# A change to a kernel

A Trainium2 kernel in raw Bass for eight cores. Each change is traced through the code before it is run; then its result is given, and at the end why.

## The inputs

From the reference program:

~~~python
D_MODEL = 1024
BATCH = 1
SEQ = 512
DEPTH = 1
DEC_BATCH = 8
DEC_SEQ = 1
PAST_LEN = 512
PAGE_SIZE = 128
HEAD_DIM = 64
HEADS_PER_GROUP = 4
DIL_GROUPS = ((128, 1), (512, 4), (2048, 16))
N_ATT_GROUPS = len(DIL_GROUPS)
ATT_WIDTH = N_ATT_GROUPS * HEADS_PER_GROUP * HEAD_DIM
ATT_OUT = HEADS_PER_GROUP * HEAD_DIM
QBLOCK = 128
POOL_WINDOWS = (2, 4, 8, 16)
N_POOL_GROUPS = len(POOL_WINDOWS)
POOL_WIDTH = D_MODEL // 2
POOL_GROUP = POOL_WIDTH // N_POOL_GROUPS
POOL_BUF = max(POOL_WINDOWS) - 1
SSM_WIDTH = D_MODEL // 2
SSM_GROUP_CH = 16
SSM_GROUPS = SSM_WIDTH // SSM_GROUP_CH
SSM_STATE = 64
N_BRANCH = 3
IN_COLS = 3 * ATT_WIDTH + POOL_WIDTH + SSM_WIDTH + N_BRANCH * D_MODEL
SPLIT_POINTS = (ATT_WIDTH, 2 * ATT_WIDTH, 3 * ATT_WIDTH,
                3 * ATT_WIDTH + POOL_WIDTH, 3 * ATT_WIDTH + POOL_WIDTH + SSM_WIDTH)
D_FF = ((8 * D_MODEL + 3 * 256 - 1) // (3 * 256)) * 256
ALPHA = (2 * DEPTH) ** 0.25
BETA = (8 * DEPTH) ** -0.25
LN_EPS = 1e-5
~~~

The reference program's inputs, by name, type and shape, before any split over the cores:

~~~text
x_prompt: float32 [1, 512, 1024]
x_sample: float32 [8, 1, 1024]
cache_k_w128: float32 [1, 8, 128, 4, 64]
cache_v_w128: float32 [1, 8, 128, 4, 64]
cache_k_w512: float32 [1, 8, 512, 4, 64]
cache_v_w512: float32 [1, 8, 512, 4, 64]
cache_k_w2048: float32 [1, 8, 512, 4, 64]
cache_v_w2048: float32 [1, 8, 512, 4, 64]
state_pool: float32 [1, 8, 15, 512]
state_ssm_re: float32 [1, 8, 32, 64]
state_ssm_im: float32 [1, 8, 32, 64]
w_in: float32 [1, 1024, 6400]
pool_w: float32 [1, 4, 128, 128]
pool_scale: float32 [1, 512]
ssm_lambda_re: float32 [1, 32, 64]
ssm_lambda_im: float32 [1, 32, 64]
ssm_b_re: float32 [1, 32, 64, 16]
ssm_b_im: float32 [1, 32, 64, 16]
ssm_c_re: float32 [1, 32, 16, 64]
ssm_c_im: float32 [1, 32, 16, 64]
ssm_d: float32 [1, 512]
ssm_log_step: float32 [1, 32]
ssm_w_glu: float32 [1, 512, 512]
w_br_att: float32 [1, 256, 1024]
w_br_pool: float32 [1, 512, 1024]
w_br_ssm: float32 [1, 512, 1024]
w_out: float32 [1, 1024, 1024]
ln1_g: float32 [1, 1024]
ln1_b: float32 [1, 1024]
ffn_w_gate: float32 [1, 1024, 2816]
ffn_w_up: float32 [1, 1024, 2816]
ffn_w_down: float32 [1, 2816, 1024]
ln2_g: float32 [1, 1024]
ln2_b: float32 [1, 1024]
~~~

## The kernel

This version passes the check below. Parts that the changes do not touch are left out, as marked.

~~~python
import math
from contextlib import ExitStack
import numpy as np
import concourse.bass as bass
from concourse import mybir
F32 = mybir.dt.float32
I32 = mybir.dt.int32
ALU = mybir.AluOpType
ACT = mybir.ActivationFunctionType
AX = mybir.AxisListType
P = 128
CORES = 8
# ... lines 13 to 15 left out
FF = 2816
# ... lines 17 to 39 left out
HALF_COLS, QUART = D // 2, D // 4
# ... lines 41 to 45 left out
TILES = 4
QUAD = P // TILES
KORDER = (0, 4, 1, 5, 2, 6, 3, 7)
FFW = 512
N_FF = -(-FF // FFW)
def group_table():
# ... lines 52 to 64 left out
        out += [(name, KD, [(win, COL_GATE + D * b + P * o) for o in range(8)])]
    for name, w, k in (("BP", "w_br_pool", 4), ("GLU", "ssm_w_glu", 4), ("BA", "w_br_att", 2), ("BS", "w_br_ssm", 4), ("OUT", "w_out", KD)):
        out += [(name, k, [(w, P * o) for o in range(4 if name == "GLU" else 8)])]
    for i in range(N_FF - 1):
        out += [(f"FF{i}", KD, [(w, FFW * i + P * q) for q in range(4) for w in ("ffn_w_gate", "ffn_w_up")])]
    out += [(f"FF{N_FF - 1}", KD, [(w, FFW * (N_FF - 1) + P * h) for h in range(2) for w in ("ffn_w_gate", "ffn_w_up")])]
    out += [("DN", KF, [("ffn_w_down", P * o) for o in range(8)])]
    return out
GROUPS = group_table()
INDEX = {name: n for n, (name, _, _) in enumerate(GROUPS)}
BLOCKS_OF = {name: k * len(panels) for name, k, panels in GROUPS}
FIRST = {}
for _name, _, _ in GROUPS:
    FIRST[_name] = sum(BLOCKS_OF[n] for n in FIRST)
N_BLOCKS = sum(BLOCKS_OF.values())
CHUNK = 16
N_CHUNKS = N_BLOCKS // CHUNK
assert N_BLOCKS % CHUNK == 0
IN_HALVES = ("Q", "KV2", "GLU")
ROWS = {name: (k, len(panels)) for name, k, panels in GROUPS
        if name in ("GA", "GP", "GS", "BP", "BS", "BA", "OUT", "DN") or name[:2] == "FF"}
TAKEN = {f"FF{i}": 6 for i in range(N_FF)}
TAKEN["DN"] = 18
def k_order(name):
    return KORDER if name == "OUT" or name[:2] == "FF" else tuple(range(ROWS[name][0]))
PANELS, PANEL_OF_CHUNK, TILED_CHUNK, LAST_TILED = {}, {}, {}, {}
TAKEN_CHUNK, LAST_TAKEN = {}, {}
_whole = _halves = 0
for _name, _k, _panels in GROUPS:
    if _name in ROWS:
        assert FIRST[_name] % CHUNK == 0 and BLOCKS_OF[_name] % CHUNK == 0
        for _c in range(FIRST[_name] // CHUNK, (FIRST[_name] + BLOCKS_OF[_name]) // CHUNK):
# ... lines 97 to 103 stand in the diff
            for _b in range(_k):
                PANEL_OF_CHUNK[(FIRST[_name] + _j * _k + _b) // CHUNK] = (_whole, _halves)
        PANELS[_name] = (0, _halves) if _name in IN_HALVES else (_whole, 0)
VEC = {}
for _name, _n in (("ln1_g", 8), ("ln1_b", 8), ("ln2_g", 8), ("ln2_b", 8), ("pool_scale", 4), ("ssm_d", 4), ("lam_re", 16),
                  ("lam_im", 16), ("log_step", 16), ("h0_re", 16), ("h0_im", 16), ("rfix", 8)):
    _at = sum(s.stop - s.start for s in VEC.values())
    VEC[_name] = slice(_at, _at + _n)
N_VEC = sum(s.stop - s.start for s in VEC.values())
IDLE = {"start": 6, "m": 4, "x1": 4}
AFTER = {"K00": [("bt", 0)], "Q": [("v", 0), ("bt", 1)], "K01": [("v", 1)], "K1": [("bt", 2)], "V1": [("v", 2)], "V00": [("bt", 3)],
         "KV2": [("v", 3)], "V01": [("vtok",)], "POOL": [("scores", 0)]}
INSIDE = {("GA", 3): [("scores", 1)], ("GA", 7): [("turn", 0)], ("GP", 3): [("turn", 1), ("dscores",)], ("GP", 7): [("y",)],
# ... lines 117 to 123 stand in the diff
    for i in range(N_CHUNKS):
        if i in starts:
            free = list(range(n, n + starts[i])) + free
            n += starts[i]
        slots.append(free.pop(0))
        free.append(slots[-1])
    return slots
def build(nc, io):
    ctx = ExitStack()
    with ctx:
        place = [((nc.sbuf_base + 31) // 32) * 32]
        def region(size):
            where = place[0]
            place[0] += (size + 31) // 32 * 32
            return where
        def at(name, shape, dt=F32, offset=None):
            where = region(4 * int(np.prod(shape[1:]))) if offset is None else offset
            return nc.alloc_sbuf_tensor_at(name, shape, dt, offset=where)
        class Area:
            def __init__(self, size):
                self.start, self.next, self.end = region(size), 0, size
            def at(self, name, shape, dt=F32):
                t = at(name, shape, dt, self.start + self.next)
                self.next += (4 * int(np.prod(shape[1:])) + 31) // 32 * 32
                assert self.next <= self.end, (name, self.next)
                return t
        class Over:
            def __init__(self, start, end):
                self.next, self.end = start, end
            def at(self, name, shape):
                t = at(name, shape, F32, self.next)
                self.next += (4 * int(np.prod(shape[1:])) + 31) // 32 * 32
                assert self.next <= self.end, (name, self.next)
                return t
        ring_slots = [at(f"ring{n}", [P, CHUNK * P]) for n in range(RING0)]
        vec = at("vec", [P, N_VEC])
        ones = at("ones", [P, P])
# ... lines 161 to 163 left out
        rstat = at("rstat", [P, 2, TILES, 6])
# ... lines 165 to 169 left out
        mask = at("mask", [P, 2, TILES])
# ... lines 171 to 184 left out
        def ring_area(name, where):
            ring_places.extend(where + 4 * CHUNK * P * n for n in range(AREAS[name][1]))
# ... lines 187 to 192 left out
        early = Area(49 * 1024)
        ring_area("early", early.start)
        tail = Over(early.start + 4 * CHUNK * P * AREAS["early"][1], early.start + early.end)
        g2, b2 = tail.at("g2", [P, WIDE]), tail.at("b2", [P, WIDE])
        ring_slots += [nc.alloc_sbuf_tensor_at(f"ring{RING0 + n}", [P, CHUNK * P], F32, offset=where) for n, where in enumerate(ring_places)]
        par = early.at("par", [P, 34, PAIRS])
        bb = early.at("bb", [P, 2, PAIRS, 16])
        t1 = early.at("t1", [P, 1024])
        t2 = early.at("t2", [P, 1024])
        rot = early.at("rot", [P, 6, 2, PAIRS])
        e = early.at("e", [P, 2, PAIRS, OWN])
        bps = [early.at(f"bp{n}", [P, 2, 4, 16, CH]) for n in range(2)]
        bt = early.at("bt", [P, 2, 4, P])
        ust = [early.at(f"ust{n}", [P, 8, T]) for n in range(4)]
        vsb = early.at("vsb", [P, 4, 2 * T])
        wrot = early.at("wrot", [P, 2, 4, OWN])
        grot = early.at("grot", [P, 2, 4, OWN])
        decay = early.at("decay", [P, 4, OWN])
        hd = early.at("hd", [P, 2, PAIRS])
# ... lines 212 to 232 left out
        late = Over(att.start, att.start + att.end)
# ... lines 234 to 239 left out
        acc = late.at("acc", [P, 2, 2 * HALF_COLS])
# ... lines 241 to 245 left out
        def sem(name):
            if name not in sems:
                sems[name] = ctx.enter_context(nc.semaphore(name))
            return sems[name]
        panel_done, half_done = sem("panel_done"), [sem("half_done0"), sem("half_done1")]
        drained = [sem("drained0"), sem("drained1")]
        tile_done = [sem(f"tile_done{q}") for q in range(TILES)]
        def wait_tiles(engine, n):
            for q in range(TILES):
                engine.wait_ge(tile_done[q], n)
# ... lines 256 to 262 left out
        def wait_group(engine, name):
            if name in ROWS:
                wait_tiles(engine, LAST_TILED[name])
# ... lines 266 to 271 left out
        def bank(name, n=0):
            return ps[:, 2 * slot_of(name) + n, :]
        def narrow(name, panels, width=T, first=0):
            return bank(name)[:, first:first + panels * width].rearrange("p (o t) -> p o t", o=panels)
        def both_banks(name, width=WIDE):
            return ps[:, 2 * slot_of(name):2 * slot_of(name) + 2, :].rearrange("p b c -> p (b c)")[:, 0:width]
        slots = chunk_slots()
        users = {}
        for i, n in enumerate(slots):
            users.setdefault(n, []).append(i)
        own = x_own[:, :, 0, :]
        def ff_part(name, up):
            if name == f"FF{N_FF - 1}":
                both = ps[:, 2 * slot_of(name):2 * slot_of(name) + 2, 0:2 * P]
                return both[:, :, P * up:P * up + P]
            return both_banks(name).rearrange("p (a s c) -> p a s c", a=3, s=2)[:, :, up, :]
        block = ctx.enter_context(nc.Block())
        @block.sync
        def _(sp):
            def weights(i):
                turn = users[slots[i]].index(i)
                if turn:
                    before = users[slots[i]][turn - 1]
                    if before in TILED_CHUNK:
                        wait_tiles(sp, TILED_CHUNK[before])
                        if before in TAKEN_CHUNK:
                            sp.wait_ge(sem("taken_done"), TAKEN_CHUNK[before])
                    else:
                        wait_panels(sp, PANEL_OF_CHUNK[before])
                elif i == AREAS["u"][0]:
                    for ct in range(4):
                        sp.wait_ge(sem(f"stacked{ct}"), 16 * 8)
                elif i == AREAS["x"][0]:
                    wait_group(sp, "V01")
                    sp.wait_ge(sem("xbar_done"), 1)
# ... lines 307 to 312 stand in the diff
            def stack(ct):
                wait_drained(sp, f"U{ct}")
                sp.wait_ge(sem("stack_zeros"), 1)
# ... lines 316 to 323 stand in the diff
            for i in range(1, RING0):
                weights(i)
            stack(0)
            stack(1)
            weights(7)
            stack(2)
            stack(3)
            for i in range(8, N_CHUNKS):
                weights(i)
            for n in range(3):
                sp.wait_ge(sem("y_done"), n + 1)
                if n == 0:
                    sp.dma_start(io["out_yd"], yout[QUAD - 1::QUAD, HALF_COLS:]).then_inc(sem("y_sent"), 16)
                else:
                    part = slice(QUART * (n - 1), QUART * n)
                    sp.dma_start(io["out_y"][:, part], yout[:, part]).then_inc(sem("y_sent"), 16)
            sp.wait_ge(sem("y_sent"), 48)
        @block.gpsimd
        def _(pool):
            count = [0]
            tt = nc.gpsimd.tensor_tensor
            def link(ins):
                count[0] += 1
                ins.then_inc(sem("pool_seq"), 1)
                pool.wait_ge(sem("pool_seq"), count[0])
            nc.gpsimd.memset(ones[:, :], 1.0)
            nc.gpsimd.memset(small[:, 0:1], EPS)
# ... lines 351 to 357 stand in the diff
            wait_drained(pool, "V01")
            wait_drained(pool, "KV2")
            for g, (k, v, c) in enumerate(((k0, v0, SEQ), (k1, v1, 2 * OWN), (k2, v2, OWN))):
                nc.gpsimd.tensor_copy(kc[:, :, DK + g:DK + g + 1], k[:, :, c:c + 1])
                link(nc.gpsimd.tensor_copy(vd[:, :, g:g + 1], v[:, :, c:c + 1]))
            for h in range(HEADS):
                r = slice(64 * (h % 2), 64 * (h % 2) + 64)
                ins = nc.gpsimd.tensor_copy(qbd[r, :, h // 2, h:h + 1],
                                            q_t[r, :, OWN:T].rearrange("p (g c) o -> p g c o", c=2)[:, :, h // 2, :])
                if h < HEADS - 1:
                    link(ins)
            ins.then_inc(sem("dec_ready"), 1)
            pool.wait_ge(sem("dec_ready"), 1)
            for n, tiles in enumerate(((k0, k1, k2), (v0, v1, v2))):
                for g, (t, c) in enumerate(zip(tiles, (OWN0, OWN, 0))):
                    ins = nc.gpsimd.tensor_copy((k_out, v_out)[n][:, 2 * g:2 * g + 2, :], t[:, :, c:c + T])
                ins.then_inc(sem("kv_packed"), 1)
        @block.tensor
        def _(pe):
            mm = nc.tensor.matmul
            def tr(out, in_):
                n = in_.partition_size()
                return nc.tensor.transpose(out, in_, ident[0:n, 0:n])
            def moves(name, j, k):
                if name[0] == "U" or name[:2] in ("K0", "V0"):
                    return [(x[:, k, 0:SPLIT], bank(name)[:, 0:SPLIT]), (x[:, k, SPLIT:COLS], bank(name, 1)[:, 0:COLS - SPLIT])]
                if name in ("K1", "V1"):
                    return [(x[:, k, PARTNER0:COLS], bank(name)[:, W1 * j:W1 * j + W1])]
                if name == "POOL":
                    out = bank(name, j // 2)[:, 2 * T * (j % 2):2 * T * (j % 2) + 2 * T]
                    return [(x_own[:, k, 0:j + 2:j + 1, :], out.rearrange("p (n t) -> p n t", n=2))]
                col = gel[:, k, :] if name == "GLU" else own[:, k, :]
                return [(col, bank(name)[:, T * j:T * j + T])]
            def start_group(name):
                n = INDEX[name]
                if n >= 2:
                    pe.wait_ge(drained[n % 2], n // 2)
            def gemm(name, blocks, panels):
                start_group(name)
                for j in range(panels):
# ... lines 398 to 409 stand in the diff
                            for g in range(2):
                                r = slice(64 * g, 64 * g + 64)
                                ins = mm(out[r], w[:, r], col, start=k == 0, stop=k == blocks - 1)
                                if k == blocks - 1:
                                    ins.then_inc(half_done[g], 1)
                            continue
                        for col, out in moves(name, j, k):
                            ins = mm(out, w, col, start=k == 0, stop=k == blocks - 1, skip_group_check=name == "POOL")
                    if name == "POOL":
                        ins = mm(moves(name, j, 0)[0][1][:, 1, :], spool[:, P * j:P * j + P], sel[:, j, :], start=False, stop=True,
                                 skip_group_check=True)
                    if name not in IN_HALVES:
                        ins.then_inc(panel_done, 1)
            def tiled(name):
                start_group(name)
                blocks, panels = ROWS[name]
                n = P * panels
                half = n // 2
                dec = QUART
                src = {"BP": yp, "BS": ys, "BA": ya, "OUT": m_t, "DN": f_t}.get(name, x1_t if name[:2] == "FF" else own)
                seeded = name in ("OUT", "DN")
                if seeded:
                    pe.wait_ge(sem("eye_done"), 1)
                    residual(name, own if name == "OUT" else x1_t)
                order = k_order(name)
                taken = TAKEN.get(name, 0)
                for i, k in enumerate(order):
                    b = FIRST[name] + i * panels
                    c = b // CHUNK
                    if b % CHUNK == 0:
                        pe.wait_ge(sem(f"chunk_in{slots[c]}"), 16 * (users[slots[c]].index(c) + 1))
                    if name == "OUT" and i % 4 == 0:
                        pe.wait_ge(sem("mt_act"), 1)
                        pe.wait_ge(sem("mt_dve"), i // 4 + 1)
                    if name == "FF0" and i % 2 == 0:
# ... lines 445 to 452 stand in the diff
                    used = (b + panels) % CHUNK == 0
                    for q in range(TILES):
                        h, g = q // 2, q % 2
                        ins = mm(bank(name)[QUAD * q:QUAD * q + QUAD, 0:half], src[:, k, QUAD * g:QUAD * g + QUAD],
                                 w[:, half * h:half * h + half], start=first, stop=last, skip_group_check=seeded)
                        if used and i < taken:
                            ins.then_inc(tile_done[q], 1)
                    at_ = [half * (q // 2) if name == f"FF{N_FF - 1}" else dec * q for q in range(TILES)]
# ... lines 461 to 476 stand in the diff
                        q = 2 * (k // 4) + g
                        mm(bank(name)[QUAD * q:QUAD * q + QUAD, P * (k % 4):P * (k % 4) + P], src[:, k, QUAD * g:QUAD * g + QUAD], eye2[:, :],
                           start=k % 4 == 0, stop=False, skip_group_check=True)
                for k in range(KD):
                    q = k // 2
                    mm(bank(name, 1)[QUAD * q:QUAD * q + QUAD, P * (k % 2):P * (k % 2) + P], src[:, k, T - QUAD:T], eye2[:, :],
                       start=k % 2 == 0, stop=False, skip_group_check=True)
            def turn_m():
                pe.wait_ge(sem("m_done"), 1)
                for b in range(2):
                    ins = tr(ps[:, 5, P * b:P * b + P], m[:, HALF_COLS + P * b:HALF_COLS + P * b + P])
                ins.then_inc(sem("m_turned"), 1)
                for n, c in enumerate((4, 6)):
                    pe.wait_ge(sem("m_done"), n + 2)
                    for b in range(2):
                        ins = tr(ps[:, c, P * b:P * b + P], m[:, 2 * P * n + P * b:2 * P * n + P * b + P])
                    ins.then_inc(sem("m_turned"), 1)
            def turn_x():
                pe.wait_ge(sem("xh_done"), 1)
                for b in range(2):
                    ins = tr(ps[:, 5, P * b:P * b + P], xh[:, HALF_COLS + P * b:HALF_COLS + P * b + P])
                ins.then_inc(sem("x_turned"), 1)
                pe.wait_ge(sem("xh_done"), 2)
                for b, c in ((0, 4), (1, 6)):
                    tr(ps[:, c, 0:P], xh[:, P * b:P * b + P]).then_inc(sem("x_turned"), 1)
                wait_drained(pe, "OUT")
                tr(ps[:, 7, 0:P], xh[:, 2 * P:3 * P]).then_inc(sem("x_turned"), 1)
                pe.wait_ge(sem("x1_dve"), 1)
                tr(ps[:, 5, 0:P], xh[:, 3 * P:4 * P]).then_inc(sem("x_turned"), 1)
            def turn_f(i):
                wait_drained(pe, f"FF{i}")
                if i >= 2:
                    pe.wait_ge(sem("ft_done"), i - 1)
                c = 6 + i % 2
                for b in range(3 if i < N_FF - 1 else 2):
                    ins = tr(ps[:, c, P * b:P * b + P], fo[:, i % 2, P * b:P * b + P])
                ins.then_inc(sem("f_turned"), 1)
            def stats(n):
                pe.wait_ge(sem("same_in"), 32)
                pe.wait_ge(sem("stat_done"), n + 1)
                for kind, groups in ((0, 2), (1, TILES)):
                    ins = mm(ps[:, 5, 256 + 32 * kind:256 + 32 * kind + 6 * groups], same[:, kind, :],
# ... lines 519 to 529 left out
            def state_in(ct):
# ... lines 531 to 534 left out
                for q in range(4):
                    for n in range(2):
                        c = 2 * T * (q % 2) + T * n
                        for g in range(2):
                            r = slice(E * g, E * g + E)
                            ins = mm(ps[r, 4 + q // 2, c:c + T], bt[:, n, q, r], ust[ct][:, 2 * q + g, :], start=True, stop=True)
# ... lines 541 to 554 left out
            def scores(hc):
# ... lines 556 to 561 left out
                for h in range(2):
                    r = slice(64 * h, 64 * h + 64)
                    mm(ps[r, 7, 0:SEQ], q_t[r, hc, 0:OWN], k0[r, hc, 0:SEQ], start=True, stop=True)
                    mm(ps[r, 6, 0:2 * OWN], q_t[r, 2 + hc, 0:OWN], k1[r, hc, 0:2 * OWN], start=True, stop=True)
                    ins = mm(ps[r, 6, 2 * OWN:3 * OWN], q_t[r, 4 + hc, 0:OWN], k2[r, hc, 0:OWN], start=True, stop=True)
# ... lines 567 to 577 left out
            def decode_scores():
# ... lines 579 to 582 left out
                for g in range(N_GROUPS):
                    for c, n in ((c0, DKEYS[g]), (DK + g, 1)):
                        for hc in range(2):
                            ins = mm(ps[0:HEADS, 6, c:c + n], qbd[:, g, hc, :], kc[:, hc, c:c + n], start=hc == 0, stop=hc == 1)
                    c0 += DKEYS[g]
                ins.then_inc(sem("ds_formed"), 1)
            def decode_turn():
# ... lines 590 to 593 left out
                for hc in range(2):
                    ins = mm(ps[32:32 + N_GROUPS, 7, P + P * hc:2 * P + P * hc], vd[:, hc, :], ident[:, :], start=True, stop=True)
                ins.then_inc(sem("dp_turned"), 1)
            def ssm_out():
                pe.wait_ge(sem("dmax_done"), 1)
                pe.wait_ge(sem("h_done"), 4)
                for ct in range(4):
                    for n in range(2):
                        for q in range(4):
                            ins = mm(ps[32 * q:32 * q + 32, 6, T * ct:T * ct + T], cw[:, n, 4 * ct + q, :], hst[:, ct, n, q, :],
# ... lines 604 to 606 left out
            def att_out():
# ... lines 608 to 610 left out
                for hc in range(2):
                    for kt in range(6):
                        n = OWN if kt == 5 else P
                        for h in range(2):
                            r = slice(64 * h, 64 * h + 64)
                            mm(ps[r, 4, T * hc:T * hc + OWN], v_tok[0:n, kt, P * hc + 64 * h:P * hc + 64 * h + 64],
                               pt[0:n, hc, P * kt + 64 * h:P * kt + 64 * h + 64], start=kt == 0, stop=kt == 5)
                    for kt in range(3):
                        n = P if kt < 2 else DCOLS - 2 * P
                        for h in range(2):
                            r = slice(64 * h, 64 * h + 64)
                            ins = mm(ps[r, 4, T * hc + OWN:T * hc + T], cv[0:n, kt, P * hc + 64 * h:P * hc + 64 * h + 64],
# ... lines 623 to 625 left out
            def pool_map():
# ... lines 627 to 629 left out
                for g in range(4):
                    ins = mm(ps[:, 5, T * g:T * g + T], poolw[:, g, :], diff[:, g, :], start=True, stop=True)
                ins.then_inc(sem("pm_formed"), 1)
            def keep_warm(n):
                pe.wait_ge(sem("ones_set"), 1)
                for _ in range(n):
                    mm(ps[:, 6, 0:4 * T], ones[:, :], x_own[:, 0, 0:4, :].rearrange("p g t -> p (g t)"), start=True, stop=True)
            def warm_up():
                pe.wait_ge(sem("ones_set"), 1)
                for _ in range(IDLE["start"]):
                    mm(ps[:, 6, 0:P], ones[:, :], ones[:, :], start=True, stop=True)
            todo = {"bt": turn_b, "v": state_in, "vtok": vtok, "scores": scores, "turn": turn, "dscores": decode_scores,
                    "dturn": decode_turn, "y": ssm_out, "pv": att_out, "pm": pool_map}
            needs = {"Q": [("own_done", 1)], "POOL": [("xbar_done", 1), ("const_in", 32)], "BP": [("yp_done", 1)], "GLU": [("gel_done", 1)],
                     "BA": [("ya_done", 1)], "BS": [("ys_done", 1)]}
            warm_up()
            for name, blocks, panels in GROUPS:
                for s, v in needs.get(name, []):
                    pe.wait_ge(sem(s), v)
                if name in ROWS:
                    if name == "FF0":
                        stats(0)
                        keep_warm(IDLE["x1"])
                        turn_x()
                    tiled(name)
                    if name == "BS":
                        keep_warm(IDLE["m"])
                        turn_m()
                    if name[:2] == "FF" and name != "FF0":
                        turn_f(int(name[2:]) - 1)
                else:
                    gemm(name, blocks, len(panels))
                for s in AFTER.get(name, []):
                    todo[s[0]](*s[1:])
            stats(1)
        @block.scalar
        def _(act):
# ... lines 667 to 673 stand in the diff
            A(par[:, 6, :], par[:, 4, :], ACT.Sin)
            A(par[:, 7, :], par[:, 5, :], ACT.Sin).then_inc(sem("sin_done"), 1)
            load(bb[:, :, :, :], io["b"], "b_in")
            load(ident[:, :], io["ident"], "ident_in")
            def loads(n):
                if n == 0:
                    load(cw[:, :, :, :], io["c"], "c_in")
                    load(spool[:, :], io["spool"], "const_in")
                    load(sel[:, :, :], io["sel"], "const_in")
                elif n == 1:
                    load(same[:, :, :], io["same"], "same_in")
                    load(mask[:, :, :], io["mask"], "same_in")
                    load(poolw[:, :, :], io["poolw"], "poolw_in")
                elif n == 2:
                    load(bias[:, :, :], io["bias"], "bias_in")
                    load(dbias[:, :], io["dbias"], "bias_in")
                else:
                    load(kc[:, :, 0:DK], io["kc"], "kc_in")
                    load(cv[:, 0:2, :], io["cv"][:, 0:2, :], "cv_in")
                    load(cv[0:DKEYS[2], 2, :], io["cv"][0:DKEYS[2], 2, :], "cv_in")
            def drain(name):
                wait_group(act, name)
                done = drained[slot_of(name)]
                if name[0] == "U":
                    n = int(name[-1])
                    by_step = u_ssm[:, n, :, 0:OWN].rearrange("p (h q) j -> p q h j", h=2)
                    A(by_step[:, 0:2], bank(name)[:, 0:SPLIT].rearrange("p (q h j) -> p q h j", q=2, h=2), ACT.Copy)
                    A(by_step[:, 2:4], bank(name, 1)[:, 0:SPLIT].rearrange("p (q h j) -> p q h j", q=2, h=2), ACT.Copy)
                    A(u_ssm[:, n, CH - 1, OWN:T], bank(name, 1)[:, COLS - SPLIT - 1:COLS - SPLIT], ACT.Copy)
                    A(u_own[:, n, :], bank(name, 1)[:, OWN0 - SPLIT:COLS - SPLIT], ACT.Copy).then_inc(done, 1)
                elif name[:2] in ("K0", "V0"):
                    dst, n = {"K": k0, "V": v0}[name[0]], int(name[-1])
                    A(dst[:, n, 0:SPLIT], bank(name)[:, 0:SPLIT], ACT.Copy)
                    A(dst[:, n, SPLIT:COLS], bank(name, 1)[:, 0:COLS - SPLIT], ACT.Copy).then_inc(done, 1)
# ... lines 708 to 773 left out
            def x1_copy():
                for b, c in ((0, 4), (2, 7)):
                    act.wait_ge(sem("x_turned"), b + 2)
                    for h in range(2):
                        k = 4 * h + b
                        g, s = (vec[:, VEC[f"ln1_{v}"]][:, k:k + 1] for v in "gb")
# ... lines 780 to 789 left out
            def f_copy(i):
                act.wait_ge(sem("f_turned"), i + 1)
                c = 6 + i % 2
                if i < N_FF - 1:
                    A(f_t[:, 4 * i:4 * i + 4, 0:OWN].rearrange("p (h b) t -> p b h t", h=2),
                      ps[:, c, 0:2 * P].rearrange("p (b h t) -> p b h t", b=2, h=2), ACT.Copy)
                    A(f_t[:, 4 * i:4 * i + 4, OWN:T], ps[:, c, 2 * P:3 * P].rearrange("p (q r) -> p q r", q=TILES)[:, :, QUAD - 1:QUAD],
                      ACT.Copy).then_inc(sem("ft_done"), 1)
                else:
                    A(f_t[:, 4 * i:4 * i + 2, 0:OWN], ps[:, c, 0:P].rearrange("p (h t) -> p h t", h=2), ACT.Copy)
                    A(f_t[:, 4 * i:4 * i + 2, OWN:T], ps[:, c, P:2 * P].rearrange("p (h r) -> p h r", h=2)[:, :, QUAD - 1:QUAD],
                      ACT.Copy).then_inc(sem("ft_done"), 1)
            def send_kv():
                for n, name in enumerate(("out_k", "out_v")):
                    act.wait_ge(sem("kv_packed"), n + 1)
                    act.dma_start(io[name], (k_out, v_out)[n][:, :, :]).then_inc(sem("kv_sent"), 16)
            def send_rest():
                wait_drained(act, "POOL")
                act.dma_start(io["out_pool"], upool[:, :, :]).then_inc(sem("pool_sent"), 16)
                act.wait_ge(sem("h_done"), 4)
                act.dma_start(io["out_h"], hfin[:, :, :, :]).then_inc(sem("h_sent"), 16)
            for step in ("U0", (loads, 0), "U1", (loads, 1), "U2", (loads, 2), "U3", (loads, 3), "K00", (bt_copy, 0), "Q", (v_copy, 0),
# ... lines 812 to 821 left out
            for i in range(N_FF):
# ... lines 823 to 825 left out
            f_copy(N_FF - 1)
# ... lines 827 to 831 left out
        def _(dve):
# ... lines 833 to 843 left out
            def cmul(out_r, out_i, a, s_r, s_i, conj, u, w, part):
# ... lines 845 to 847 left out
                tt(out_r, part(u, 0), part(w, 1), ALU.add if conj else ALU.subtract)
                link(tt(out_i, part(u, 1), part(w, 0), ALU.subtract if conj else ALU.add))
# ... lines 850 to 870 left out
            def params():
# ... lines 872 to 886 left out
                for n, name in ((LR, "lam_re"), (LI, "lam_im"), (ST, "log_step")):
                    ins = V.tensor_copy(v(n), vec[:, VEC[name]])
# ... lines 889 to 923 left out
                for _ in range(3):
# ... lines 925 to 929 left out
            def powers(ct):
                aq, bp = slice(4 * ct, 4 * ct + 4), bps[ct % 2]
# ... lines 932 to 936 left out
                for n, k in enumerate((1, 2, 4)):
# ... lines 938 to 948 left out
            def spread():
# ... lines 950 to 956 left out
                h0 = vec[:, VEC["h0_re"].start:VEC["h0_im"].stop].rearrange("p (n a) -> p n a", n=2)
# ... lines 958 to 961 left out
            def scan(ct):
                aq = slice(4 * ct, 4 * ct + 4)
# ... lines 964 to 988 left out
            def decode():
                r = slice(0, HEADS)
# ... lines 991 to 997 left out
            def gelu():
                dve.wait_ge(sem("y_formed"), TILES)
                for ct in range(4):
                    c = VEC["ssm_d"].start + ct
                    ins = V.scalar_tensor_tensor(gel[:, ct, :], u_own[:, ct, :], vec[:, c:c + 1], ps[:, 6, T * ct:T * ct + T],
# ... lines 1003 to 1009 left out
            def pool_scale():
                dve.wait_ge(sem("pm_formed"), 1)
                s = vec[:, VEC["pool_scale"]].unsqueeze(2).broadcast_to([P, 4, T])
# ... lines 1013 to 1016 left out
            def branch(name):
# ... lines 1018 to 1030 left out
                if name == "BS":
                    for i, part in enumerate(PARTS):
                        ins = V.scalar_tensor_tensor(wide[:, part], tg[:, n, part], 1.0, both_banks(name)[:, part], ALU.add, ALU.mult)
# ... lines 1034 to 1038 left out
                        tell(V.scalar_tensor_tensor(m[:, part], wide[:, part], 0.25, z[:, part], ALU.mult, ALU.add), "m_done")
            PARTS = (slice(HALF_COLS, WIDE), slice(0, QUART), slice(QUART, HALF_COLS))
            def decode_column(ready, src, dst):
                dve.wait_ge(sem(ready), 1)
                view = src.rearrange("p (b q r) -> p q b r", b=2, q=TILES)[:, :, :, QUAD - 1]
                return view, dst[:, :, T - 1].rearrange("p (q b) -> p q b", q=TILES)
# ... lines 1045 to 1050 left out
            def moments(n, name):
                dve.wait_ge(sem("same_in"), 32)
                wait_group(dve, name)
                V.bn_stats(stat[:, 0, :], bank(name)[:, 0:HALF_COLS])
                link(V.bn_stats(stat[:, 1, :], bank(name, 1)[:, 0:QUART]))
                tell(V.tensor_tensor(rstat[:, :, :, :], stat[:, :, :].unsqueeze(2).broadcast_to([P, 2, TILES, 6]),
                                     mask[:, :, :].unsqueeze(3).broadcast_to([P, 2, TILES, 6]), ALU.mult), "stat_done")
# ... lines 1058 to 1063 left out
            def norm_first():
                moments(0, "OUT")
                inverse(0)
                for i, part in enumerate(PARTS):
                    kind = 1 if i == 0 else 0
                    ins = V.tensor_scalar(xh[:, part], both_banks("OUT")[:, part], mv[:, kind, 0:1], rstd[:, kind:kind + 1],
# ... lines 1070 to 1075 left out
                g, b = (vec[:, VEC[f"ln1_{c}"]].rearrange("p (q b) -> p q b", q=TILES) for c in "gb")
                link(V.tensor_tensor(dst, view, g, ALU.mult))
                tell(V.tensor_tensor(dst, dst, b, ALU.add), "x1_dve")
                for b, c in ((1, 6), (3, 5)):
                    dve.wait_ge(sem("x_turned"), b + 2)
                    for h in range(2):
                        k = 4 * h + b
                        g, s = (vec[:, VEC[f"ln1_{v}"]][:, k:k + 1] for v in "gb")
# ... lines 1084 to 1096 left out
            def take(name, first, last):
                blocks, panels = ROWS[name]
                n, side, src = P * panels, TAKEN_SIDE[name], f_t if name == "DN" else x1_t
                for i, k in list(enumerate(k_order(name)))[first:last]:
                    b = FIRST[name] + i * panels
                    c = b // CHUNK
                    if b % CHUNK == 0:
                        dve.wait_ge(sem(f"chunk_in{slots[c]}"), 16 * (users[slots[c]].index(c) + 1))
                    if name == "DN" and k % 4 == 0:
                        dve.wait_ge(sem("ft_done"), k // 4 + 1)
                    w = ring_slots[slots[c]][:, P * (b % CHUNK):P * (b % CHUNK) + n]
                    out, token = acc[:, side, 0:n], src[:, k, T - 1:T]
                    if i == 0:
                        older = list(TAKEN).index(name) - 2
                        if older >= 0:
                            wait_group(dve, list(TAKEN)[older])
                        ins = V.tensor_scalar(out, w, token, None, ALU.mult)
                    else:
                        ins = V.scalar_tensor_tensor(out, w, token, out, ALU.mult, ALU.add)
                    if (b + panels) % CHUNK == 0 or i == TAKEN[name] - 1:
                        tell(ins, "taken_done")
                    else:
                        link(ins)
            def norm_last():
                moments(1, "DN")
                dve.wait_ge(sem("gb_in"), 32)
                for i, part in enumerate(PARTS):
                    kind = 1 if i == 0 else 0
                    V.scalar_tensor_tensor(yout[:, part], both_banks("DN")[:, part], mv[:, kind, 0:1], g2[:, part], ALU.subtract, ALU.mult
                                           ).then_inc(sem("y_scaled"), 1)
                inverse(1)
                for i, part in enumerate(PARTS):
                    kind = 1 if i == 0 else 0
                    dve.wait_ge(sem("y_scaled"), i + 1)
                    V.scalar_tensor_tensor(yout[:, part], yout[:, part], rstd[:, kind:kind + 1], b2[:, part], ALU.mult, ALU.add
                                           ).then_inc(sem("y_done"), 1)
            def averages():
                def step(s):
                    c = P * (s % 4) + OWN * (s // 4)
                    return x[:, :, c:c + OWN]
                def total(g, w=slice(0, OWN)):
# ... lines 1138 to 1144 stand in the diff
                V.tensor_tensor(total(2), step(3), step(2), add)
                link(V.tensor_tensor(total(3), step(1), step(0), add))
                V.tensor_tensor(total(1), total(1), total(0), add)
                link(V.tensor_tensor(total(2), total(2), total(3), add))
                link(V.tensor_tensor(total(2), total(2), total(1), add))
                V.tensor_tensor(total(3, slice(1, OWN)), total(2, slice(1, OWN)), total(2, slice(0, OWN - 1)), add)
                link(V.tensor_copy(total(3, slice(0, 1)), total(2, slice(0, 1))))
                rfix = vec[:, VEC["rfix"]].rearrange("p (g t) -> p g t", g=4).unsqueeze(2).broadcast_to([P, 4, KD, 2])
                link(V.tensor_tensor(xbar[:, :, :, 0:2], xbar[:, :, :, 0:2], rfix, ALU.mult))
                for g in range(4):
                    ins = V.scalar_tensor_tensor(xbar[:, g], xbar[:, g], 1.0 / POOL_W[g], x[:, :, OWN0:COLS], ALU.mult, ALU.subtract)
                ins.then_inc(sem("xbar_done"), 1)
            dve.wait_ge(sem("vec_in"), 16)
            params()
            powers(0)
            powers(1)
            rotations()
            spread()
            powers(2)
            scan(0)
            powers(3)
            scan(1)
            averages()
            scan(2)
            scan(3)
            dve.wait_ge(sem("bias_in"), 32)
            scores(0)
            scores(1)
            normalise(0)
            normalise(1)
            decode()
            gelu()
# ... lines 1177 to 1183 left out
            take("FF0", 0, TAKEN["FF0"])
            for i in range(N_FF):
                if i < N_FF - 1:
                    take(f"FF{i + 1}", 0, 2)
                    swiglu(i)
                    take(f"FF{i + 1}", 2, TAKEN[f"FF{i + 1}"])
                else:
                    take("DN", 0, 2)
                    swiglu(i)
                    take("DN", 2, TAKEN["DN"])
            norm_last()
def core_constants(core):
# ... lines 1196 to 1204 left out
    for h in range(HEADS):
        at = 0
        for g in range(N_GROUPS):
# ... lines 1208 to 1210 left out
            r = slice(64 * (h % 2), 64 * (h % 2) + 64)
# ... lines 1212 to 1218 left out
    for g, w in enumerate(POOL_W):
# ... lines 1220 to 1222 left out
    same = np.stack([r[:, None] % n == r[None, :] % n for n in (P // 2, QUAD)], axis=1)
    mask = np.stack([r[:, None] // n == np.arange(TILES)[None, :] for n in (P // 2, QUAD)], axis=1)
    return {"bias": bias, "dbias": dbias, "rfix": rfix.reshape(P, 8), "sel": sel, "ident": np.eye(P, dtype=np.float32), "same": same, "mask": mask}
def build_program(nc):
    shapes = {"stream": [N_CHUNKS, P, CHUNK * P], "x": [P, KD, COLS], "vec": [P, N_VEC], "b": [P, 2, PAIRS, 16],
              "c": [P, 2, PAIRS, 32], "ident": [P, P], "spool": [PBUF, MIX], "sel": [PBUF, 4, T],
              "poolw": [P, 4, P], "bias": [P, 2, KEYS], "dbias": [HEADS, DCOLS], "kc": [P, 2, DK], "cv": [P, 3, 2 * P],
              "same": [P, 2, P], "mask": [P, 2, TILES], "g2": [P, WIDE], "b2": [P, WIDE]}
    outs = {"out_k": [P, 6, T], "out_v": [P, 6, T], "out_pool": [P, 4, T], "out_h": [P, 2, PAIRS, 2], "out_y": [P, HALF_COLS],
            "out_yd": [TILES, QUART]}
    io = {n: nc.dram_tensor(n, s, F32, kind="ExternalInput").ap() for n, s in shapes.items()}
    io.update({n: nc.dram_tensor(n, s, F32, kind="ExternalOutput").ap() for n, s in outs.items()})
    build(nc, io)
# ... lines 1236 to 1240 left out
def core_inputs(core, a):
# ... lines 1242 to 1254 left out
    out["vec"] = np.concatenate([cols[n] for n in VEC], axis=1)
    b, c = np.zeros((2, E, 2, PAIRS, 16), np.float32), np.zeros((2, E, 2, PAIRS, 2, 16), np.float32)
    for n, (bn, cn) in enumerate((("ssm_b_re", "ssm_c_re"), ("ssm_b_im", "ssm_c_im"))):
# ... lines 1258 to 1269 left out
    for n, name in (("g2", "ln2_g"), ("b2", "ln2_b")):
        row = np.asarray(a[name][0])
        out[n] = np.concatenate([np.repeat(row.reshape(2, HALF_COLS), OWN, axis=0), np.repeat(row.reshape(TILES, QUART), QUAD, axis=0)], axis=1)
    out.update(const)
    return {n: np.ascontiguousarray(v, dtype=np.float32) for n, v in out.items()}
def weight_stream(a):
    blocks = []
    for name, k, panels in GROUPS:
        if name in ROWS:
            by_panel = [a[w][0][:, c:c + P].reshape(k, 1, P, P) for w, c in panels]
            blocks.append(np.concatenate(by_panel, axis=1)[list(k_order(name))].reshape(-1, P, P))
        else:
            for w, c in panels:
                blocks.append(a[w][0][:, c:c + P].reshape(k, P, P))
    s = np.concatenate(blocks).reshape(N_CHUNKS, CHUNK, P, P)
    return np.ascontiguousarray(s.transpose(0, 2, 1, 3).reshape(N_CHUNKS, P, CHUNK * P))
def kernel(**inputs):
# ... lines 1287 to 1291 left out
    stream = weight_stream(a)
    r = run_bass_kernel_spmd(nc, [{"stream": stream, **core_inputs(c, a)} for c in range(CORES)], core_ids=list(range(CORES)))
# ... lines 1294 to 1302 left out
    for g, w in enumerate(WINDOWS):
# ... lines 1304 to 1315 left out
~~~

## The check

Each version is built for the chip and then run in the instruction-level simulator with its race detector on. The run must end, and the outputs must be finite and agree with the reference within bounds. A version can fail by a data race, a semaphore race, a deadlock, NaN or inf, wrong values, a read of memory that it has not written, or a refusal by the build. The simulator fills memory that was never written with NaN and refuses most reads of bytes that still belong to an earlier tile.

## Change 1, to the kernel above

~~~diff
--- before.py
+++ after.py
@@ -97,7 +97,9 @@
             TILED_CHUNK[_c] = 1 + max([0, *TILED_CHUNK.values(), *LAST_TILED.values()])
             if _c < (FIRST[_name] + TAKEN.get(_name, 0) * len(_panels)) / CHUNK:
                 LAST_TAKEN[_name] = TAKEN_CHUNK[_c] = len(TAKEN_CHUNK) + 1
-        LAST_TILED[_name] = TILED_CHUNK[_c] + (_name in TAKEN)
+        if _name == "DN":
+            TILED_CHUNK[_c] += 1
+        LAST_TILED[_name] = TILED_CHUNK[_c] + (_name in TAKEN and _name != "DN")
     else:
         for _j in range(len(_panels)):
             _whole, _halves = _whole + (_name not in IN_HALVES), _halves + (_name in IN_HALVES)
@@ -117,7 +119,8 @@
           ("GS", 1): [("dturn",)], ("GS", 2): [("pm",)], ("GS", 4): [("pv",)]}
 TAKEN_SIDE = {name: n % 2 for n, name in enumerate(TAKEN)}
 RING0 = 7
-AREAS = {"u": (9, 1), "x": (18, 2), "early": (27, 5)}
+AREAS = {"u": (9, 1), "x": (18, 2), "early": (21, 5)}
+LATE_CONSTANTS = 45
 def chunk_slots():
     free, slots, n = list(range(RING0)), [], RING0
     starts = {first: count for first, count in AREAS.values()}
@@ -307,6 +310,7 @@
                     sp.wait_ge(sem("own_done"), 1)
                 elif i == AREAS["early"][0]:
                     sp.wait_ge(sem("h_done"), 4)
+                if i == LATE_CONSTANTS:
                     for t, src in ((g2, "g2"), (b2, "b2")):
                         sp.dma_start(t[:, :], io[src]).then_inc(sem("gb_in"), 16)
                 sp.dma_start(ring_slots[slots[i]][:, :], io["stream"][i]).then_inc(sem(f"chunk_in{slots[i]}"), 16)
@@ -316,8 +320,11 @@
                 for g in range(8):
                     sp.dma_start(ust[ct][:, g, :], u_ssm[16 * g:16 * g + 16, ct, :, :]).then_inc(sem(f"stacked{ct}"), 16)
             half = CHUNK * P // 2
-            sp.dma_start(ring_slots[0][:, 0:half], io["stream"][0][:, 0:half]).then_inc(sem("first_in"), 16)
-            sp.dma_start(x[:, 0:2, :], io["x"][:, 0:2, :]).then_inc(sem("x_in0"), 16)
+            sp.dma_start(vec[:, :], io["vec"]).then_inc(sem("vec_in"), 16)
+            for n in range(2):
+                part = slice(half * n // 2, half * (n + 1) // 2)
+                sp.dma_start(ring_slots[0][:, part], io["stream"][0][:, part]).then_inc(sem("first_in"), 16)
+                sp.dma_start(x[:, n, :], io["x"][:, n, :]).then_inc(sem("x_in0"), 16)
             for n in range(1, 4):
                 sp.dma_start(x[:, 2 * n:2 * n + 2, :], io["x"][:, 2 * n:2 * n + 2, :]).then_inc(sem(f"x_in{n}"), 16)
             sp.dma_start(ring_slots[0][:, half:], io["stream"][0][:, half:]).then_inc(sem("chunk_in0"), 16)
@@ -351,7 +358,7 @@
             nc.gpsimd.memset(qbd[:, :, :, :], 0.0).then_inc(sem("ones_set"), 1)
             nc.gpsimd.memset(u_ssm[:, :, 0:CH - 1, OWN:], 0.0).then_inc(sem("stack_zeros"), 1)
             for n in range(4):
-                pool.wait_ge(sem(f"x_in{n}"), 16)
+                pool.wait_ge(sem(f"x_in{n}"), 32 if n == 0 else 16)
             nc.gpsimd.tensor_copy(own, x[:, :, OWN0:COLS]).then_inc(sem("own_done"), 1)
             pool.wait_ge(sem("ident_in"), 16)
             nc.gpsimd.tensor_scalar(eye2[:, :], ident[:, :], 2.0 * ALPHA, None, ALU.mult).then_inc(sem("eye_done"), 1)
@@ -398,12 +405,12 @@
                     for k in range(blocks):
                         b = FIRST[name] + j * blocks + k
                         i = b // CHUNK
-                        if b == 0:
-                            pe.wait_ge(sem("first_in"), 16)
+                        if b in (0, CHUNK // 4):
+                            pe.wait_ge(sem("first_in"), 16 if b == 0 else 32)
                         elif b % CHUNK == 0 or b == CHUNK // 2:
                             pe.wait_ge(sem(f"chunk_in{slots[i]}"), 16 * (users[slots[i]].index(i) + 1))
-                        if name == "U0" and k % 2 == 0:
-                            pe.wait_ge(sem(f"x_in{k // 2}"), 16)
+                        if name == "U0" and (k % 2 == 0 or k == 1):
+                            pe.wait_ge(sem(f"x_in{k // 2}"), 16 if k != 1 else 32)
                         w = ring_slots[slots[i]][:, P * (b % CHUNK):P * (b % CHUNK) + P]
                         if name in IN_HALVES:
                             (col, out), = moves(name, j, k)
@@ -445,8 +452,6 @@
                         pe.wait_ge(sem("x1_dve"), 1)
                         pe.wait_ge(sem(("x1_act", "x1_dve")[i // 2 % 2]), (1, 2, 2, 3)[i // 2])
                     if name == "DN" and k % 4 == 0:
-                        if k == 4 * (N_FF - 1):
-                            turn_f(N_FF - 1)
                         pe.wait_ge(sem("ft_done"), k // 4 + 1)
                     w = ring_slots[slots[c]][:, P * (b % CHUNK):P * (b % CHUNK) + n]
                     first, last = i == 0 and not seeded, i == blocks - 1
@@ -461,16 +466,18 @@
                     if i >= taken:
                         for q in range(TILES):
                             ins = mm(bank(name, 1)[QUAD * q:QUAD * q + QUAD, 0:dec], src[:, k, T - QUAD:T], w[:, at_[q]:at_[q] + dec],
-                                     start=i == taken and not seeded, stop=last and not taken, skip_group_check=seeded or taken > 0)
+                                     start=i == taken and not seeded, stop=last and (name == "DN" or not taken), skip_group_check=seeded or taken > 0)
                             if used:
                                 ins.then_inc(tile_done[q], 1)
                     for s in INSIDE.get((name, i), []):
                         todo[s[0]](*s[1:])
-                if taken:
-                    pe.wait_ge(sem("taken_done"), LAST_TAKEN[name])
-                    for q in range(TILES):
-                        mm(bank(name, 1)[QUAD * q:QUAD * q + QUAD, 0:dec], ones[:, 0:QUAD], acc[:, TAKEN_SIDE[name], at_[q]:at_[q] + dec],
-                           start=False, stop=True, skip_group_check=True).then_inc(tile_done[q], 1)
+                    if name == "DN" and i == 8:
+                        turn_f(N_FF - 1)
+                    if taken and i == (blocks - 3 if name == "DN" else blocks - 1):
+                        pe.wait_ge(sem("taken_done"), LAST_TAKEN[name])
+                        for q in range(TILES):
+                            mm(bank(name, 1)[QUAD * q:QUAD * q + QUAD, 0:dec], ones[:, 0:QUAD], acc[:, TAKEN_SIDE[name], at_[q]:at_[q] + dec],
+                               start=False, stop=last, skip_group_check=True).then_inc(tile_done[q], 1)
             def residual(name, src):
                 for k in range(KD):
                     for g in range(2):
@@ -667,7 +674,6 @@
             A = nc.scalar.activation
             def load(dst, src, name):
                 act.dma_start(dst, src).then_inc(sem(name), 16)
-            load(vec[:, :], io["vec"], "vec_in")
             act.wait_ge(sem("ones_set"), 1)
             A(small[:, 17:18], small[:, 0:1], ACT.Sin)
             act.wait_ge(sem("angle_done"), 1)
@@ -1138,7 +1144,7 @@
                     return xbar[:, g, :, w]
                 add = ALU.add
                 for n in range(4):
-                    dve.wait_ge(sem(f"x_in{n}"), 16)
+                    dve.wait_ge(sem(f"x_in{n}"), 32 if n == 0 else 16)
                 V.tensor_copy(xbar[:, :, :, OWN:T], x[:, :, SEQ:COLS].unsqueeze(1).broadcast_to([P, 4, KD, 1]))
                 V.tensor_tensor(total(0), step(7), step(6), add)
                 V.tensor_tensor(total(1), step(5), step(4), add)
~~~

### Trace

1. The hunks, in order:
- DN bookkeeping: `TILED_CHUNK` of DN's last chunk grows by 1, and `LAST_TILED["DN"]` loses its extra 1 (`tile_done` targets).
- `AREAS["early"]` starts at chunk 21 instead of 27; `LATE_CONSTANTS = 45` is new.
- The `g2`/`b2` loads move from the "early" branch to chunk 45 (`gb_in`).
- On SP, `vec` is loaded first (`vec_in`). The first half of chunk 0 becomes two DMAs on `first_in`, and `x[:, 0:2]` becomes two DMAs on `x_in0`.
- Pool waits for `x_in0` 32 instead of 16.
- PE in `gemm` waits for `first_in` at 16 and 32, and `x_in0` at 16 and 32.
- `turn_f(N_FF - 1)` moves from before k = 20 to after i = 8 of DN (PSUM bank 7).
- The ones-matmul over `acc` moves inside the loop, at i = 19 for DN; the `stop` flags follow.
- ACT loses its load of `vec`.
- DVE in `averages` waits for `x_in0` 32.

2. DN counts. DN has 8 panels and KF blocks of k; `FF = 2816` gives KF = 22, so 176 blocks, 11 chunks, two values of i per chunk. Call the count before DN T. `used` is true at i = 1, 3, ..., 21. For i < 18 the first loop increments `tile_done[q]`; for i = 19 and 21 the column loop does. Chunk 9 of DN reaches T + 10 at i = 19. The taken matmul follows in the same iteration and gives T + 11. The last chunk gives T + 12 at i = 21. The table assigns T + 1 ... T + 11 and then adds 1 to the last `_c`, so T + 12, and `LAST_TILED` is T + 12. Did the added 1 go to the wrong chunk? `_c` after the loop is the last chunk, so the counts agree.

3. The FF groups. They have 8 values of k and `taken` 6, so `i == blocks - 1` is i = 7. There `last` is true, so the ones-matmul still has `stop=True`; the earlier column matmuls still have `stop=False`, as `name == "DN" or not taken` is false. The order and `LAST_TILED` with its extra 1 are unchanged. For DN the accumulation is seeded by `residual`, the ones-matmul has `start=False, stop=False` at i = 19, and the column matmul of i = 21 carries `stop`. No `first_mm` is added, so no bits are cleared.

4. Can the DN moves deadlock? `turn_f(5)` waits for FF5 drained and `ft_done` 4. The DVE order is `take("DN", 0, 2)`, `swiglu(5)`, `take("DN", 2, 18)`. The first take needs DN's first chunk and `ft_done` 1, and at i = 0 waits for the group `list(TAKEN)[4]`, FF4. None needs PE past i = 8. `swiglu(5)` needs FF5's last tile, already issued. `f_copy(3)` gives `ft_done` 4 after `turn_f(3)`, issued after FF4. Bank 7 was read last by `f_copy(3)`, which the wait covers. At k = 20 PE waits for `ft_done` 6, from `f_copy(5)` after `turn_f(5)` at i = 8. At i = 19 it waits for the DVE's `LAST_TAKEN["DN"]`; the DVE's last take, i = 17, needs `ft_done` 5 from `f_copy(4)`. `turn_f(4)` was issued after FF5. The chunks for i up to 17 do not depend on PE reaching i = 19. This closes without a cycle.

5. Early area at chunk 21. `chunk_slots` puts the new slots in front: slot 7 at chunk 9, 8 and 9 at chunk 18, 10 to 14 at chunk 21. Chunk 20 therefore takes an old slot, and the numbering stays in the order u, x, early. At i = 21 the slot's `turn` is 0, so `sp.wait_ge(sem("h_done"), 4)` is reached; chunks 22 to 25 follow it in SP's program order. `h_done` comes from the scans, whose inputs end with `("v", 3)` after KV2. The full group table and the end of `scan` are left out, so the lifetime of every early buffer rests on this unchanged wait. No printed line contradicts it.

6. `g2` and `b2` at chunk 45. The `if` is separate from the chain, so it runs whatever `turn` is. It is later in SP's order than the `h_done` wait, and `norm_last` waits for `gb_in` 32, the full sum of both loads. This closes.

7. `vec` on SP. The DVE's `wait_ge(sem("vec_in"), 16)` stays and is the only producer's full count. ACT reads `vec` in `x1_copy` after `x_turned`, itself downstream of DVE work that followed `vec_in`. This closes.

8. The byte ranges of the split loads. `half` is 1024, so the parts are columns 0:512 and 512:1024. Blocks 0 to 3 use 0:512; block 4 is `CHUNK // 4` and waits for 32; block 8 waits for `chunk_in0`. `x[:, 0, :]` is used at k = 0, `x[:, 1, :]` at k = 1 after the wait for 32. Pool and DVE wait for 32. The ranges are right.

9. Are the waits for 16 sound? SP issues, with no wait between them:
`sp.dma_start(ring_slots[0][:, part], ...).then_inc(sem("first_in"), 16)` twice, and
`sp.dma_start(x[:, n, :], ...).then_inc(sem("x_in0"), 16)` twice.
So both DMAs of each semaphore are in flight together. PE does `pe.wait_ge(sem("first_in"), 16 if b == 0 else 32)` at b = 0 and `wait_ge(x_in0, 16)` at k = 0. Each DMA spans 128 partitions and so uses 16 engines, each posting +1 on its own. The Trainium skill's DMA page says that with two DMAs in flight on one semaphore, the later one's early engine completions can fill the earlier one's count, and that completion is not FIFO per issuing engine. For example 12 increments from n = 0 and 4 from n = 1 make 16, and PE would read weights or x with four engines' shares missing.

10. Does some other line order the two DMAs? SP's program order is issue order only, and no wait on `first_in` or `x_in0` stands between n = 0 and n = 1. `warm_up` waits only for `ones_set`. Nothing closes it. The printed waits on other summed DMA semaphores are for whole sums: `gb_in` 32, `same_in` 32, `const_in` 32, `bias_in` 32, `stacked` 128, `y_sent` 48. The `chunk_in` waits at partial multiples are separated by the slot-reuse waits. The new waits for 16 are the only partial ones with two DMAs open.

11. Weighing. The DN moves, counts, areas and `vec` close. What remains is that the waits for 16 on `first_in` and `x_in0` can be met by increments of different DMAs. It stands at the first matmul of U0 and on every schedule as a property of the semaphore use. The same hole leaves the matmul's reads unordered with the loads, but the wait itself is what is ambiguous. The forecast is a semaphore race at `first_in` or `x_in0`.

Verdict before the run: it fails with a semaphore race (chance of passing: 12 in 100).

### Result

The version failed with a semaphore race.

~~~text
SemaphoreRace: PE (I-537) waits for semaphore $110 first_in >= 16, which can be met by SP (I-149) (incremented it to 16) and also by SP (I-151) (incremented it to 32): on hardware the wait may pass after either.
~~~

## Trying a fix

Step 9 found this fault. PE I-537 is the wait for `first_in` ($110) at 16; I-149 and I-151 are SP's two unordered loads, raising it to 16 and 32. Each load needs its own semaphore; `x_in0` has the same slip and is mended likewise.

~~~diff
--- before.py
+++ after.py
@@ -324,6 +324,6 @@
             for n in range(2):
                 part = slice(half * n // 2, half * (n + 1) // 2)
-                sp.dma_start(ring_slots[0][:, part], io["stream"][0][:, part]).then_inc(sem("first_in"), 16)
-                sp.dma_start(x[:, n, :], io["x"][:, n, :]).then_inc(sem("x_in0"), 16)
+                sp.dma_start(ring_slots[0][:, part], io["stream"][0][:, part]).then_inc(sem(f"first_in{n}"), 16)
+                sp.dma_start(x[:, n, :], io["x"][:, n, :]).then_inc(sem(f"x_in{4 * n}"), 16)
             for n in range(1, 4):
                 sp.dma_start(x[:, 2 * n:2 * n + 2, :], io["x"][:, 2 * n:2 * n + 2, :]).then_inc(sem(f"x_in{n}"), 16)
@@ -358,6 +358,6 @@
             nc.gpsimd.memset(qbd[:, :, :, :], 0.0).then_inc(sem("ones_set"), 1)
             nc.gpsimd.memset(u_ssm[:, :, 0:CH - 1, OWN:], 0.0).then_inc(sem("stack_zeros"), 1)
-            for n in range(4):
-                pool.wait_ge(sem(f"x_in{n}"), 32 if n == 0 else 16)
+            for n in range(5):
+                pool.wait_ge(sem(f"x_in{n}"), 16)
             nc.gpsimd.tensor_copy(own, x[:, :, OWN0:COLS]).then_inc(sem("own_done"), 1)
             pool.wait_ge(sem("ident_in"), 16)
@@ -407,9 +407,9 @@
                         i = b // CHUNK
                         if b in (0, CHUNK // 4):
-                            pe.wait_ge(sem("first_in"), 16 if b == 0 else 32)
+                            pe.wait_ge(sem(f"first_in{4 * b // CHUNK}"), 16)
                         elif b % CHUNK == 0 or b == CHUNK // 2:
                             pe.wait_ge(sem(f"chunk_in{slots[i]}"), 16 * (users[slots[i]].index(i) + 1))
                         if name == "U0" and (k % 2 == 0 or k == 1):
-                            pe.wait_ge(sem(f"x_in{k // 2}"), 16 if k != 1 else 32)
+                            pe.wait_ge(sem(f"x_in{k // 2 if k != 1 else 4}"), 16)
                         w = ring_slots[slots[i]][:, P * (b % CHUNK):P * (b % CHUNK) + P]
                         if name in IN_HALVES:
@@ -1144,6 +1144,6 @@
                     return xbar[:, g, :, w]
                 add = ALU.add
-                for n in range(4):
-                    dve.wait_ge(sem(f"x_in{n}"), 32 if n == 0 else 16)
+                for n in range(5):
+                    dve.wait_ge(sem(f"x_in{n}"), 16)
                 V.tensor_copy(xbar[:, :, :, OWN:T], x[:, :, SEQ:COLS].unsqueeze(1).broadcast_to([P, 4, KD, 1]))
                 V.tensor_tensor(total(0), step(7), step(6), add)
~~~

Each of the four loads now has one semaphore with one increment of 16, so no wait can be met by another load. PE, Pool and DVE wait for both parts of `x[:, 0:2]` before they use them. The patch adds two semaphores; the total in use is not printed. The larger risk is a second fault hidden behind this one, likely in the earlier start of the early area, though its `h_done` wait remains. A pass is expected. Chance of passing: 86 in 100.

The patched version passed the check.

The pass confirms the cause: once each of the four loads has its own semaphore, the checker reports neither this race nor another fault. The patched version was not run on a chip. The patch cures the fault, adds no order beyond the change's own waits, and gives up nothing of the split; PE can still start after the first parts of the weights and of `x`. The `x_in0` hunks had no run of their own, so they are not proven singly.

## Why change 1 failed

The rule that decides the case is on the Trainium skill's DMA page: the 16 increments of a DMA come from engines that finish independently, so two DMAs in flight on one semaphore can fill each other's count. A DMA's increment that a wait for another DMA's increments did not count is safe only when it is ordered after the wait or after the increments that the wait counted. Here it was ordered after neither.

Before the change, `first_in` and `x_in0` each had a single load, so 16 was the full sum.

A chip could be harmed: by that page PE may start with part of the first quarter's weights not landed. No chip run shows it (not run).

The trace in hindsight. Steps 9 and 10 decided it, and they hold. Step 2's DN counts hold when recounted: 22 × 8 = 176 blocks, 11 chunks, and T + 12 at i = 21. Step 9's 12 + 4 = 16 is an example, not a measurement.

Step 5 rested partly on left-out lines, the end of `scan` and part of the group table. The failing run settles none of the other moves. The patched version keeps the DN, area and `vec` changes and passes the simulator check, which settles those doubts for the checker only.

To carry over. When a load is split into several DMAs that keep one semaphore, look for a wait on less than the full sum while more than one of them is open; give each piece that is waited for separately its own semaphore, or order the later piece's load after the wait or after the earlier load's completion.
